# A change to a kernel

A Trainium2 kernel in Tile. Each change is traced through the code before it is run; then its result is given, and at the end why.

## The inputs

From the reference program:

~~~python
D_MODEL = 1024
BATCH = 1
SEQ = 256
DEPTH = 2
GRID_W = 64
CTX_LEN = 256
MIX = D_MODEL
D_A = MIX // 2
D_B = MIX // 2
D_C = MIX // 2
D_D = MIX // 2
CONV_A = 31
CONV_B = 4
CONV_C = 3
PAD_A = (CONV_A // 2, CONV_A // 2)
PAD_B = (2, 1)
PAD_C = (1, 1)
LRU_BLOCK = 128
N_LRU_BLOCKS = D_B // LRU_BLOCK
LRU_C = 8.0
HEAD_DIM = 64
N_HEADS_D = D_D // HEAD_DIM
WIN_H = 8
WIN_W = 16
N_EXPERTS = 16
N_GROUPS = 4
EXPERTS_PER_GROUP = N_EXPERTS // N_GROUPS
TOP_K = 2
D_FF = 512
EPS = 1e-6
N_EVEN = (DEPTH + 1) // 2
N_ODD = DEPTH // 2
kernel_name = 'hybrid_conv_lru_shortconv_natten_moe_dit'
_drawn_inputs = setup_inputs
def setup_inputs(seed: int = 0) -> dict:
    key = jax.random.key(seed)
    ks = jax.random.split(key, 32)
    D = D_MODEL
    def nrm(k, shape, s):
        return jax.random.normal(k, shape, jnp.float32) * s
    a_base = jax.random.uniform(ks[17], (N_EVEN, 2, D_B), jnp.float32, 0.9, 0.999) ** (1.0 / LRU_C)
    b_lambda = jnp.log(a_base) - jnp.log1p(-a_base)
    return {
        'x': nrm(ks[0], (BATCH, SEQ, D), 1.0),
        'c': nrm(ks[1], (BATCH, D), 1.0),
        'ctx': nrm(ks[2], (BATCH, CTX_LEN, D), 1.0),
        'c_ctx': nrm(ks[3], (D,), 1.0),
        'ada_w': nrm(ks[4], (DEPTH, D, 6 * D), 0.5 * D ** -0.5),
        'ada_b': nrm(ks[5], (DEPTH, 6 * D), 0.01),
        'norm_mix_g': 1.0 + nrm(ks[6], (DEPTH, D), 0.05),
        'norm_ffn_g': 1.0 + nrm(ks[7], (DEPTH, D), 0.05),
        'w_out': nrm(ks[8], (DEPTH, MIX, D), MIX ** -0.5),
        'ab_w_in': nrm(ks[9], (N_EVEN, D, 2 * D_A + 2 * D_B), D ** -0.5),
        'a_dw_w': nrm(ks[10], (N_EVEN, CONV_A, D_A), CONV_A ** -0.5),
        'a_dw_b': nrm(ks[11], (N_EVEN, D_A), 0.01),
        'a_ln_g': 1.0 + nrm(ks[12], (N_EVEN, D_A), 0.05),
        'a_ln_b': nrm(ks[13], (N_EVEN, D_A), 0.01),
        'b_conv_w': nrm(ks[14], (N_EVEN, CONV_B, D_B), CONV_B ** -0.5),
        'b_conv_b': nrm(ks[15], (N_EVEN, D_B), 0.01),
        'b_gate_w': nrm(ks[16], (N_EVEN, 2, 2, N_LRU_BLOCKS, LRU_BLOCK, LRU_BLOCK), LRU_BLOCK ** -0.5),
        'b_gate_b': nrm(ks[18], (N_EVEN, 2, 2, D_B), 0.01),
        'b_lambda': b_lambda,
        'cd_w_in': nrm(ks[19], (N_ODD, D, 3 * D_C + 3 * D_D), D ** -0.5),
        'c_conv_w': nrm(ks[20], (N_ODD, CONV_C, D_C), CONV_C ** -0.5),
        'd_rpb': nrm(ks[21], (N_ODD, N_HEADS_D, 2 * WIN_H - 1, 2 * WIN_W - 1), 0.1),
        'router_w': nrm(ks[22], (D, N_EXPERTS), D ** -0.5),
        'router_bias': nrm(ks[23], (N_EXPERTS,), 0.01),
        'moe_w_gate': nrm(ks[24], (DEPTH, N_EXPERTS, D, D_FF), D ** -0.5),
        'moe_w_up': nrm(ks[25], (DEPTH, N_EXPERTS, D, D_FF), D ** -0.5),
        'moe_w_down': nrm(ks[26], (DEPTH, N_EXPERTS, D_FF, D), D_FF ** -0.5),
        'final_g': 1.0 + nrm(ks[27], (D,), 0.05),
    }
def setup_inputs(seed=0):
    import zlib
    import numpy as np
    out = dict(_drawn_inputs(seed))
    spreads = {}
    factors = {'a_dw_b': 8.0, 'a_ln_g': 4.336, 'a_ln_b': 8.0, 'b_gate_b': 24.83, 'd_rpb': 34.16}
    for name, (base, spread) in spreads.items():
        noise = np.random.default_rng([zlib.crc32(name.encode()), seed]).standard_normal(out[name].shape)
        drawn = base * np.exp(spread * noise) if base else spread * noise
        out[name] = __import__('jax').numpy.asarray(drawn.astype(out[name].dtype))
    for name, factor in factors.items():
        out[name] = (out[name] * factor).astype(out[name].dtype)
    return out
~~~

## The kernel

This version passes the check below. Parts that the changes do not touch are left out, as marked.

~~~python
from collections import deque
from contextlib import ExitStack, contextmanager
import concourse.bass as bass
from concourse import mybir
F32 = mybir.dt.float32
F32R = mybir.dt.float32r
BF = mybir.dt.bfloat16
I32 = mybir.dt.int32
AF = mybir.ActivationFunctionType
OP = mybir.AluOpType
AX = mybir.AxisListType
D = 1024
# ... lines 13 to 22 left out
RAWM0, RAWM1 = 1, 0
# ... lines 24 to 30 left out
DIAG = lambda n: n % 2
# ... lines 32 to 40 left out
POOL_TAPS = 0
PE_TAPS = 16
# ... lines 43 to 49 left out
PL_A, PL_B, PL_C = (), (), ()
# ... lines 51 to 57 left out
class Feeder:
    def __init__(self, tc, pool):
# ... lines 60 to 62 left out
        self.extra, self.n, self.ahead, self.only = None, 0, 3, False
        self.gate = self.extra2 = self.hl = None
        self.np, self.part = 0, []
        self.ada, self.na, self.ns, self.pool_lo = None, 0, 0, 0
    def add(self, src, inner, columns=False):
        self.todo.append((src, inner, columns))
# ... lines 69 to 78 left out
    def ada_tile(self):
        self.na += 1
        if not self.ada or self.na % (2 * self.ada[1]) >= self.ada[1]:
            return self.raw_tile(True)
        return self.ada[0].tile([128, 2048], F32, name="rawm", tag="rawm", bufs=self.ada[1])
    def load(self, n=99):
        limit = self.slots() if self.extra else 2
        while self.todo and len(self.loaded) < limit and n:
# ... lines 87 to 89 left out
            if self.gate is not None:
                self.nc.vector.tensor_copy(t[:, 0:1], self.last)
            dst = t.rearrange("p (k f) -> p k f", f=inner)
            if callable(src):
                src = src()
            if type(src) is tuple:
                for i, part in enumerate(src):
                    self.nc.sync.dma_start(dst[:, :, 128 * i:128 * i + 128], part)
            else:
                self.nc.sync.dma_start(dst, src)
            self.loaded.append((t, columns))
# ... lines 101 to 105 left out
    def one(self):
# ... lines 107 to 113 left out
        (t, columns), h = self.part.pop(0)
# ... lines 115 to 120 left out
        with self.tc.high_priority(offset=self.boost):
            nc.scalar.activation(h3, src, AF.Copy, scale=1.0 if self.gate is None else self.gate)
# ... lines 123 to 125 left out
        self.ready.append((hi, lo))
# ... lines 127 to 136 left out
def backbone_kernel(tc, x, c, ctx, c_ctx, ada_w, ada_b, norm_mix_g, norm_ffn_g, w_out,
                    ab_w_in, a_dw_w, a_dw_b, a_ln_g, a_ln_b, b_conv_w, b_conv_b, b_gate_w, b_gate_b, b_lambda,
                    cd_w_in, c_conv_w, d_rpb, router_w, router_bias, moe_w_gate, moe_w_up, moe_w_down, final_g,
# ... lines 140 to 146 left out
def _body(tc, nc, pool, psum, dram, a):
    dbg = a["dbg"] or {}
    V, S, G, T, Q = nc.vector, nc.scalar, nc.gpsimd, nc.tensor, nc.sync
    MARKS.clear()
    def mark(label, ins):
        MARKS.append((label, ins.ins.name))
    def dump(name, ap):
        if name in dbg:
            Q.dma_start(dbg[name], ap.bitcast(F32) if ap.dtype == F32R else ap)
    def dump_h(name):
        if name in dbg:
            Q.dma_start(dbg[name], H)
    def open_pool(name, side=None):
        cm = tc.tile_pool(name=name, bufs=1, reuse_waits="tile", **({"side": side} if side else {}))
        return cm, cm.__enter__()
    def close_pool(cm):
        cm.__exit__(None, None, None)
    XENG = {"V": V, "G": G}
    @contextmanager
    def in_order():
# ... lines 167 to 170 left out
        assert nc.cur_bb is cur
# ... lines 172 to 178 left out
    feed = Feeder(tc, pool)
    turns = [0, True]
    def bank(hold=False):
# ... lines 182 to 184 left out
    def tmp(n=512, dt=F32):
        return pool.tile([128, 512], dt, name="tmp", tag="tmp", bufs=NTMP)[:, :n]
    ident = pool.tile([128, 128], F32, name="ident")
    G.memset(ident, 0.0)
    G.affine_select(out=ident, in_=ident, pattern=[[-1, 128]], base=0, channel_multiplier=1,
                    compare_op=OP.not_equal, fill=1.0)
    CR = tmp()
    Q.dma_start(CR[0:8, :128], a["c"].rearrange("o (k p) -> (o k) p", p=128))
    Q.dma_start(CR[8:16, :128], a["c_ctx"].rearrange("(k p) -> k p", p=128))
    H = pool.tile([128, 4, D], F32, name="H")
    def load_h():
        for r, nm in enumerate(("x", "ctx")):
            Q.dma_start(H[:, 2 * r:2 * r + 2], a[nm][0].rearrange("(t p) d -> p t d", p=128))
# ... lines 198 to 201 left out
    PRa, PRb = tmp(), tmp()
    prow = {}
    def rows_of(dst, items):
        n = 0
        for name, ap in items:
            Q.dma_start(dst[n:n + ap.shape[0], :128], ap)
            prow[name] = n
            n += ap.shape[0]
    def tr(ap, o=1):
        return ap.rearrange("(k p) -> k p", p=128) if o == 1 else ap
    rows_of(PRa, (("gmix", a["norm_mix_g"].rearrange("l (k p) -> (l k) p", p=128)),
# ... lines 213 to 219 stand in the diff
                      ("a_ln_b", a["a_ln_b"].rearrange("o (k p) -> (o k) p", p=128)),
                      ("b_conv_w", a["b_conv_w"].rearrange("o t (k p) -> (o t k) p", p=128)),
                      ("b_conv_b", a["b_conv_b"].rearrange("o (k p) -> (o k) p", p=128)),
                      ("b_gate_b", a["b_gate_b"].rearrange("o d g (k p) -> (o d g k) p", p=128)),
# ... lines 224 to 231 stand in the diff
        Q.dma_start(RB, a["router_bias"].unsqueeze(0).broadcast_to([128, NE]))
    RW = pool.tile([128, 8, NE], F32, name="RW")
    RB = pool.tile([128, NE], F32, name="RB")
    RM_ = pool.tile([128, 2, 8, NE], F32, name="RWm")
    CB = pool.tile([128, 2, NE], F32, name="CB")
    def router_prep(layer):
        A = Am[layer]
        sh2 = pool.tile([128, 8, 2], F32, name="sh2", tag="sh2", bufs=1)
        for t in range(2):
            pt = bank()
            for kk in range(4):
                T.transpose(pt[:, 128 * kk:128 * kk + 128], A[:, t, 128 * kk:128 * kk + 128], ident)
            v = pt.rearrange("p (kk j r) -> p kk j r", kk=4, j=4)
            for j in range(2):
# ... lines 246 to 248 left out
                else:
                    for r in range(2):
                        V.tensor_tensor(RM_[:, r, ks], RW[:, ks], v[:, :, j, r:r + 1].broadcast_to([128, 4, NE]), OP.mult)
# ... lines 252 to 256 left out
        for r in range(2):
            T.matmul(pc[:, NE * r:NE * r + NE], ident[:2, r:r + 1].broadcast_to([2, 128]), cb2[:2], start=True, stop=True)
# ... lines 259 to 263 left out
    gsum = pool.tile([128, 32], F32, name="gsum")
    V.tensor_tensor(gsum, ident[:, 0:32], ident[:, 32:64], OP.add)
    V.tensor_tensor(gsum, gsum, ident[:, 64:96], OP.add)
    V.tensor_tensor(gsum, gsum, ident[:, 96:128], OP.add)
    def ada_unit(layer, t, i):
        s = feed.ada_tile()
        if t:
            src = a["ada_w"][layer, 128 * i:128 * i + 128, 2048 * t:2048 * (t + 1)]
            Q.dma_start(s, src)
        else:
            c0 = 1024 * (i % 2) + 256 * (i // 2)
            src = a["ada_w"][layer, :, c0:c0 + 256].rearrange("(k p) n -> p k n", p=128)
            Q.dma_start(s.rearrange("p (k f) -> p k f", f=256), src)
        return s
    Am = [pool.tile([128, 2, 512], F32, name=f"Am{l}") for l in range(2)]
    def row_params(layer):
        src = a["ada_b"][layer].rearrange("(t j n) -> j t n", t=3, j=4)
        for r in range(2):
            Q.dma_start(Am[layer][r::32], src[:, 1:3])
# ... lines 283 to 287 left out
    T.transpose(pc[:, :16], CR[:16, :128], ident[:16, :16])
# ... lines 289 to 294 left out
    class Ada:
        def __init__(self, layer, t):
            self.layer, self.t, self.k, self.pa, self.q, self.fin = layer, t, 0, None, deque(), None
        def load(self, n=1):
            for _ in range(n):
                k = self.k + len(self.q)
                if k < 8:
                    self.q.append(ada_unit(self.layer, self.t, k))
        def step(self, n=1):
            for _ in range(n):
# ... lines 305 to 314 left out
                else:
                    if self.pa is None:
# ... lines 317 to 319 left out
                if self.k == 8:
                    mark(f"ada{self.layer}{self.t}", r)
                    self.finish()
        def finish(self):
# ... lines 324 to 326 left out
            if t == 2:
                GF = tmp()
                for r in range(2):
                    Q.dma_start(GF[r:64:32], a["norm_ffn_g"][l].rearrange("(j n) -> j n", j=2))
# ... lines 331 to 335 left out
    def rstd(i, sq=None):
        sq = tmp() if sq is None else sq
        for nh in range(2):
            S.activation(sq, Hh(i, nh), AF.Square, accum_out=ss[:, 2 * i + nh:2 * i + nh + 1])
        r = rs[:, i:i + 1]
        G.tensor_tensor(r, ss[:, 2 * i:2 * i + 1], ss[:, 2 * i + 1:2 * i + 2], OP.add)
# ... lines 342 to 348 stand in the diff
    SHs = [pool.tile([128, 8, 2], F32, name=f"SH{l}") for l in range(2)]
    def channel_vectors(layer, s, i):
        pa = bank()
        for k in range(8):
            j = k % 4
            T.matmul(pa[32 * j:32 * j + 32, :256], condT[:, k], s[:, 256 * k:256 * k + 256], start=k < 4, stop=k >= 4)
        A0 = tmp(256)
        (V.tensor_copy if layer == 0 else S.copy)(A0, pa[:, :256])
        return lambda: channel_finish(layer, A0, i)
    def channel_finish(layer, A0, i):
        pt = bank()
        k0 = i - i % 2
        for c in range(2):
            r = T.matmul(pt[:, 2 * c:2 * c + 2], A0[:, 128 * c:128 * c + 128], gsum[:, 0:2], start=True, stop=True)
        bo = prow[f"ada_b{layer}"] + 8 * (i % 2) + k0
        b = PRT[:, bo:bo + 2].unsqueeze(2).broadcast_to([128, 2, 2])
        dst = (SCs if i % 2 else SHs)[layer][:, k0:k0 + 2]
        V.tensor_tensor(dst, pt[:, :4].rearrange("p (c r) -> p c r", c=2), b, OP.add)
        if i % 2:
            go = prow["gmix"] + 8 * layer + k0
            g = PRT[:, go:go + 2].unsqueeze(2).broadcast_to([128, 2, 2])
            V.scalar_tensor_tensor(dst, dst, 1.0, g, OP.add, OP.mult)
# ... lines 371 to 374 left out
    def proj_k(pt, nT, wp, k):
        whi, wlo = (w.rearrange("p (k f) -> p k f", f=128) for w in wp)
        xh, xl = xhl(nT, k)
        for m, (l, r) in enumerate(((whi[:, k], xh), (whi[:, k], xl), (wlo[:, k], xh))):
            ins = T.matmul(pt, l, r, start=k == 0 and m == 0, stop=k == 7 and m == 2)
        return ins
    def proj(nT, wp):
        pt = bank()
        for k in range(8):
            ins = proj_k(pt, nT, wp, k)
        mark("proj", ins)
        return pt
    def norm_T(layer, pl, ada=None, each=None):
        diag = tmp().rearrange("p (i c) -> p i c", i=4)
        for i in range(4):
            rstd(i)
            V.tensor_scalar(diag[:, i], ident, rs[:, i:i + 1], None, OP.mult)
        SC, SH = SCs[layer], SHs[layer]
        nT = [pl.tile([128, 2048], F32R, name="nT", tag="nT", bufs=4) for _ in range(4)]
        for k in range(8):
            if ada and k % 2 == 0:
                ada.step(2)
            pt = bank()
            for i in range(4):
                T.matmul(pt[:, 128 * i:128 * i + 128], Hi(i)[:, 128 * k:128 * k + 128], diag[:, i], start=True, stop=True)
            t = tmp()
            for r in range(2):
# ... lines 402 to 404 left out
                else:
                    S.activation(t[:, hs], pt[:, hs], AF.Identity, scale=SC[:, k, r:r + 1], bias=SH[:, k, r:r + 1])
            hi, lo = xhl(nT, k)
            S.activation(hi, t, AF.Copy)
# ... lines 409 to 415 left out
    def split_to(dst_hi, dst_lo, src, eng=G):
        S.activation(dst_hi, src, AF.Copy)
        eng.tensor_tensor(dst_lo, src, dst_hi.bitcast(F32), OP.subtract)
    pp = bank()
    T.transpose(pp[:, :48], PRa[:48, :128], ident[:48, :48])
    V.tensor_copy(PRT[:, :48], pp[:, :48])
# ... lines 422 to 425 left out
    def vg_unit(g):
        feed.add(tuple(abw[:, :, 512 * b + 128 * g:512 * b + 128 * g + 128] for b in range(2)), 256, True)
    def half_unit(b):
        for h in range(2):
            feed.add(abw[:, :, 512 * b + 256 * h:512 * b + 256 * h + 256], 256, True)
    ada00 = Ada(0, 0)
    vg_unit(3)
    def load_ada(n):
        feed.extra, feed.only = (P0, FIRST), True
        ada00.load(n)
        feed.extra, feed.only = None, False
# ... lines 437 to 446 stand in the diff
        for nh in range(2):
            feed.add(w0[:, 4 * kh:4 * kh + 4, 512 * nh:512 * nh + 512], 512)
    feed.load()
    late_params()
    class Early:
        def __init__(self, n):
            self.n, self.wps, self.pts = n, None, None
        def __call__(self, nT, k):
            if self.wps is None:
                self.wps = [feed.get() for _ in range(self.n)]
                self.pts = [bank() for _ in range(self.n)]
            for wp, pt in zip(self.wps, self.pts):
                proj_k(pt, nT, wp, k)
    early = Early(2)
    nT = norm_T(0, PL, ada00, early)
# ... lines 462 to 473 stand in the diff
    lam = PRT[:, prow["b_lam"]:prow["b_lam"] + 8]
    S.activation(w8[:, 0], lam, AF.Abs)
    S.activation(w8[:, 0], w8[:, 0], AF.Exp, scale=-1.0)
    G.tensor_scalar(w8[:, 1], w8[:, 0], 2.0, None, OP.add)
# ... lines 478 to 494 left out
                pend[0].step()
                if pend[0].k == 8:
                    pend.popleft()
    def seg(ap):
# ... lines 499 to 505 stand in the diff
        pt = vg[1] if vg else proj(nT, feed.get())
        sg = tmp()
        S.activation(sg, pt, AF.Sigmoid)
# ... lines 509 to 541 stand in the diff
        gws[d] = PR_.tile([128, 2, 4, 128], F32, name="gw", tag="gw", bufs=1)
        Q.dma_start(gws[d], a["b_gate_w"][0, d].rearrange("g n k j -> k g n j"))
    ubs = [PR_.tile([128, 2, 260], F32, name="ub")]
# ... lines 545 to 556 stand in the diff
        for t in range(4):
            w = param("b_conv_w", 4 * t + g)
            if t == 0:
                V.tensor_scalar(acc, ub[:, :, 0:256], w, param("b_conv_b", g), OP.mult, OP.add)
            else:
                V.scalar_tensor_tensor(acc, ub[:, :, t:t + 256], w, acc, OP.mult, OP.add)
    rg, iv, th = [None, None], [None, None], [None, None]
    def lru_gates(d):
        rg[d] = PR_.tile([128, 2048], F32, name="rg", tag="rg", bufs=1)
        iv[d] = PR_.tile([128, 2048], F32, name="iv", tag="iv", bufs=1)
        th[d] = PR_.tile([128, 2048], F32, name="th", tag="th", bufs=2)
        for g in range(4):
            s_ = slice(512 * g, 512 * g + 512)
            for q in range(2):
                pt = bank()
                T.matmul(pt, gws[d][:, q, g], vl[:, s_], start=True, stop=True)
                S.activation((rg, iv)[q][d][:, s_], pt, AF.Sigmoid, bias=param("b_gate_b", 8 * d + 4 * q + g))
            S.activation(th[d][:, s_], rg[d][:, s_], AF.Tanh, scale=SP8[:, 4 * d + g:4 * d + g + 1])
            (G if g in PL_A else V).tensor_tensor(iv[d][:, s_], iv[d][:, s_], vl[:, s_], OP.mult)
    def lru_coeff(d):
        for g in range(4):
            s_ = slice(512 * g, 512 * g + 512)
            S.activation(rg[d][:, s_], rg[d][:, s_], AF.Exp, scale=NSP8[:, 4 * d + g:4 * d + g + 1])
            a2 = tmp()
            S.activation(a2, rg[d][:, s_], AF.Square)
            V.scalar_tensor_tensor(th[d][:, s_], a2, 1.0, th[d][:, s_], OP.add, OP.mult)
    def lru_scan(d):
        for g in range(4):
            s_ = slice(512 * g, 512 * g + 512)
            S.activation(th[d][:, s_], th[d][:, s_], AF.Sqrt)
            (G if g in PL_B else V).tensor_tensor(iv[d][:, s_], iv[d][:, s_], th[d][:, s_], OP.mult)
            y = th[d]
            if d == 0:
                lo, hi = 512 * g, 512 * g + 256
                cs, ls = slice(hi, hi + 256), slice(lo, lo + 256)
                V.tensor_tensor_scan(y[:, cs], rg[d][:, cs], iv[d][:, cs], 0.0, OP.mult, OP.add)
# ... lines 593 to 613 stand in the diff
        T.matmul(pb, ident[:, c0:c0 + 1].broadcast_to([128, 128]), A[:, third - 1], start=True, stop=True)
        return pb
    def gates(A, gb, ntile):
        nr = (ntile + 1) // 2
        for r in range(nr):
            for nh in range(2):
                S.activation(gb[:, 1024 * r + 512 * nh:1024 * r + 512 * nh + 512], row_bc(A, 1, 0, r, nh), AF.Copy)
# ... lines 621 to 633 left out
    def add_part(layer, j, part, number=None):
        def src(nm, k0, k1):
            if number is None:
# ... lines 637 to 643 left out
    def out_proj(gb, m_of, ntile, kh, last):
        for nh in range(2):
            pts_ = [bank() for _ in range(ntile)]
            ws = None
            if last and nh:
                feed.ahead = 1
                ws = [feed.get(), feed.get()]
            order = [(k2, i) for k2 in range(2) for i in range(ntile)]
            for k2, i in sorted(order, key=lambda o: o[1]) if ws else order:
                if ws or i == 0:
                    hi, lo = ws[k2] if ws else feed.get()
                if True:
                    for k in range(2):
# ... lines 657 to 660 left out
                        for q, (l, r_) in enumerate(((xh, wh), (xh, wl), (xl, wh))):
                            ins = T.matmul(pts_[i], l, r_, start=m == 0 and q == 0, stop=m == 3 and q == 2)
                    if k2:
                        t = tmp()
                        go = 1024 * (i // 2) + 512 * nh
                        V.tensor_tensor(t, pts_[i], gb[:, go:go + 512], OP.mult)
                        hs = Hh(i, nh)
# ... lines 668 to 687 stand in the diff
    for g in range(4):
        s_ = slice(512 * g, 512 * g + 512)
        (G if g in PL_C else V).tensor_tensor(th[1][:, s_], th[0][:, s_], th[1][:, s_], OP.add)
        ins = (G if g in PL_C else V).tensor_tensor(th[1][:, s_], th[1][:, s_], gg[:, s_], OP.mult)
        split_to(mT[1][:, s_], mT[3][:, s_], th[1][:, s_])
    mark("lru", ins)
    ada_fill(40)
    feed.ada = None
# ... lines 696 to 698 left out
    feed.extra, feed.n = (PX, RAWB0), -1
    feed.pool_lo = 0
# ... lines 701 to 705 left out
    def columns(i, junk, last):
        for k4 in range(2):
            pt = bank()
            for k in range(4):
                T.transpose(pt[:, 128 * k:128 * k + 128], Hi(i)[:, 128 * (4 * k4 + k):128 * (4 * k4 + k) + 128], ident)
# ... lines 711 to 721 left out
    def normed(layer, r, nh):
# ... lines 723 to 725 left out
        if G in [XENG[c] for c in engs]:
            sh = tmp()
            S.activation(sh, psh, AF.Copy)
# ... lines 729 to 731 left out
            XENG[engs[i]].tensor_tensor(x_, x_, sh if engs[i] == "G" else psh, OP.add)
        if nh and layer == 0:
            for i in range(2):
                Q.dma_start(XN[128 * (2 * r + i):128 * (2 * r + i) + 128], xn[:, D * i:D * i + D])
    def out_route(layer, gb, m_of, ntile, junk, prep=None):
        def do(steps):
            for step in steps.split():
# ... lines 739 to 741 left out
                elif step[0] == "C":
# ... lines 743 to 752 left out
        feed.ahead = 3
# ... lines 754 to 758 left out
    if PMADD:
        us_ = tmp()
        PMADD_E = {"G": G, "V": V}
        for n, g in enumerate((2, 1, 0)):
            PMADD_E[PMADD[n]].tensor_tensor(us_, us_ if n else u2[:, 1536:], u2[:, 512 * g:512 * g + 512], OP.add)
        T.matmul(pm, onesm, us_, start=True, stop=True)
    else:
        for g in (3, 2, 1, 0):
            T.matmul(pm, onesm, u2[:, 512 * g:512 * g + 512], start=g == 3, stop=g == 0)
    sqs = []
    for g in range(4):
        s_ = slice(512 * g, 512 * g + 512)
        V.tensor_tensor(u2[:, s_], u2[:, s_], pm, OP.subtract)
        sqs.append(tmp())
        S.activation(sqs[g], u2[:, s_], AF.Square)
# ... lines 774 to 777 left out
            (V if PVADD[g - 1] == "V" else G).tensor_tensor(sqs[0], sqs[0], sqs[g], OP.add)
        sqs = sqs[:1]
    for i in range(4):
        for g, sq in enumerate(sqs):
            T.matmul(pvar[:, i:i + 1], sq[:, 128 * i:128 * i + 128], onesm[:, 0:1], start=g == 0, stop=g == len(sqs) - 1)
    V.tensor_scalar(rs, pvar[:, :4], EPS, None, OP.add)
    G.tensor_tensor(rs, rs, half.broadcast_to([128, 4]), OP.pow)
    sd = tmp()
    for i in range(4):
        V.tensor_scalar(sd[:, 128 * i:128 * i + 128], ident, rs[:, i:i + 1], 512.0, OP.mult, OP.mult)
# ... lines 788 to 791 left out
    for g in range(4):
        s_ = slice(512 * g, 512 * g + 512)
        V.tensor_tensor(u2[:, s_], u2[:, s_], prs, OP.mult)
        ins = S.activation(u2[:, s_], u2[:, s_], AF.Silu, scale=param("a_ln_g", g), bias=param("a_ln_b", g))
        split_to(mT[0][:, s_], mT[2][:, s_], u2[:, s_], V if g % 2 else G)
    mark("conformer", ins)
# ... lines 798 to 802 left out
    x2 = PW.tile([128, 2048], F32, name="xcol", tag="u2", bufs=1)
# ... lines 804 to 812 left out
    feed.extra2, feed.n = (PY, RAWC0), RAWA + RAWB0 - 1
    dump_h("H")
    iota = pool.tile([128, 128], F32, name="iota")
    G.iota(iota, pattern=[[1, 128]], base=0, channel_multiplier=0, allow_small_or_imprecise_dtypes=True)
    tri = pool.tile([128, 128], BF, name="tri")
    G.memset(tri, 1.0)
    G.affine_select(out=tri, in_=tri, pattern=[[1, 128]], base=0, channel_multiplier=-1, compare_op=OP.is_gt, fill=0.0)
# ... lines 820 to 823 left out
    G.affine_select(out=lowm, in_=lowm, pattern=[[1, 4], [-1, 4]], base=0, channel_multiplier=0,
                    compare_op=OP.is_gt, fill=0.0)
# ... lines 826 to 830 left out
    for i in range(4):
        G.memset(RM[:, i, :, 1], 256.0 * (i - 16))
        G.memset(RM[:, i, :, 3], 128.0 * (i - 32))
        G.tensor_copy(RM[:, i, :, 2], pcol[:, 0:1].broadcast_to([128, NE]))
# ... lines 835 to 851 left out
    one = pool.tile([128, 1], F32, name="one")
    odispi = pool.tile([128, 2], I32, name="odispi")
    opos = pool.tile([128, 4], F32, name="opos")
    def ranks(dst, src, ng):
        t1 = tmp()[:, :16 * ng].rearrange("p (g a b) -> p g a b", a=4, b=4)
        t2 = tmp()[:, :16 * ng].rearrange("p (g a b) -> p g a b", a=4, b=4)
        me = src.unsqueeze(3).broadcast_to([128, ng, 4, 4])
        ot = src.unsqueeze(2).broadcast_to([128, ng, 4, 4])
        V.tensor_tensor(t1, ot, me, OP.is_equal)
        V.tensor_tensor(t1, t1, lowm.unsqueeze(1).broadcast_to([128, ng, 4, 4]), OP.mult)
        V.tensor_tensor(t2, ot, me, OP.is_gt)
        V.tensor_tensor(t1, t1, t2, OP.add)
        V.tensor_reduce(dst, t1, AX.X, OP.add)
    def overflow(layer, nt, pl, pos, prepare=None, expert=None, finish=None):
        top = 128 * nt if layer == 0 else 128 * nt + 64
        rv = nc.values_load(cnti[0:1, NE:NE + 1], min_val=0, max_val=top)
        with tc.If(rv > 128):
# ... lines 869 to 873 left out
            else:
# ... lines 875 to 877 left out
                xs, hid, hT = [tmp(), tmp()], tmp(), tmp()
# ... lines 879 to 882 left out
            with tc.For_i(0, NE, 1) as e:
                re = nc.values_load(cnti[0:1, bass.ds(e, 1)], min_val=0, max_val=top)
                we = expert(e) if expert else e
                for q in range(1, nt if layer == 0 else nt + 1):
                    with tc.If(re > 128 * q):
                        V.tensor_scalar(opos[:, :nt], pos[:, :nt, bass.ds(e, 1)].rearrange("p t o -> p (t o)"), -128.0 * q,
                                        None, OP.add)
                        V.tensor_tensor(pm[:, :nt], iota.unsqueeze(1).broadcast_to([128, nt, 128]),
                                        opos[:, :nt].unsqueeze(2).broadcast_to([128, nt, 128]), OP.is_equal)
# ... lines 892 to 901 left out
                        for k in range(8):
                            T.transpose(b_[2 + k // 4][:, 128 * (k % 4):128 * (k % 4) + 128], xg[:, k::8], ident)
                        V.tensor_copy(xs[0], b_[2])
                        V.tensor_copy(xs[1], b_[3])
                        for b, nm in ((0, "moe_w_gate"), (1, "moe_w_up")):
                            wsrc = a[nm][layer][bass.ds(we, 1)].rearrange("o (p k) f -> p (o k) f", p=128)
                            for h in range(4):
                                Q.dma_start(w[h % 2].rearrange("p (k f) -> p k f", f=512), wsrc[:, 2 * h:2 * h + 2])
# ... lines 910 to 914 left out
                        for k in range(4):
                            T.transpose(b_[3][:, 128 * k:128 * k + 128], hid[:, k::4], ident)
                        V.tensor_copy(hT, b_[3])
                        wsrc = a["moe_w_down"][layer][bass.ds(we, 1)].rearrange("o (p k) n -> p (o k) n", p=128)
                        for k in range(4):
                            Q.dma_start(w[k % 2], wsrc[:, k:k + 1].rearrange("p k n -> p (k n)"))
# ... lines 921 to 929 left out
    def route(layer, nt):
# ... lines 931 to 935 left out
        ins = S.activation(score[:, :nt], selt[:, :nt], AF.Sigmoid)
        mark("router", ins)
        dump(f"score{layer}", score)
        se, sc = selt[:, :n_], score[:, :n_]
        V.tensor_tensor(se, sc, RB.unsqueeze(1).broadcast_to([128, n_, NE]), OP.add)
# ... lines 941 to 953 left out
        V.tensor_tensor(mk4, mk4, grk[:, :n_].rearrange("p t g -> p (t g)").unsqueeze(2).broadcast_to([128, 4 * n_, 4]), OP.mult)
# ... lines 955 to 965 left out
    def moe(layer, nt, pl, before_tail=None):
# ... lines 967 to 970 left out
        def slots(e):
            pm_ = pool.tile([128, 4, 128], BF, name="pm", tag="pm", bufs=2)[:, :n_]
            V.tensor_tensor(pm_, iota.unsqueeze(1).broadcast_to([128, n_, 128]),
# ... lines 974 to 1004 left out
        def unit(out_, s, wp, k0, m, last):
            hi, lo = wp
            for k in range(2):
# ... lines 1008 to 1010 left out
                for l, r_ in ((xh, wh), (xh, wl), (xl, wh)):
                    ins = T.matmul(out_, l, r_, start=m == 0, stop=m == last)
# ... lines 1013 to 1120 left out
        for e in (NE - 2, NE - 1):
            dcol = pool.tile([128, 4], F32, name="dcol", tag="dcol", bufs=2)
            V.tensor_scalar(dcol[:, :nt], toff[:, :nt], disp[:, e, 1:2], None, OP.add)
            PT = tmp(dt=F32R)
# ... lines 1125 to 1127 left out
        for i in range(nt):
            for nh in range(2):
# ... lines 1130 to 1137 left out
                ins = (V if nh else G).tensor_tensor(Hh(i, nh), Hh(i, nh), t, OP.add)
# ... lines 1139 to 1156 left out
    def moe_latent(pl, xn):
# ... lines 1158 to 1161 left out
        at = [0] * NE
# ... lines 1163 to 1229 left out
        feed.gate, feed.boost = one, GBOOST
        feed.split()
        feed.gate, feed.boost = None, BOOST
# ... lines 1233 to 1237 left out
        before = tmp()[:, :NE]
# ... lines 1239 to 1287 left out
        def combine(j, PT, y):
            for i in range(2):
                for nh in range(2):
                    for q in range(2):
                        ins = T.matmul(acc[i][nh], PT[:, 128 * i:128 * i + 128], y[:, D * q + 512 * nh:D * q + 512 * nh + 512],
                                       start=j == 0 and q == 0, stop=j == NE - 1 and q == 1)
            return ins
        def passes(st, outs, n):
            per = 3 - len(outs)
            for k in range(n * per):
# ... lines 1298 to 1301 left out
                for m, (l, w_) in enumerate(mm):
                    for o, po in enumerate(outs):
                        c0 = 512 * (k % per + o)
                        ins = T.matmul(po, l, w_[:, c0:c0 + 512], start=k == 0 and m == 0,
                                       stop=k == n * per - 1 and m == len(mm) - 1)
            return ins
        feed.pool_lo, feed.boost, feed.ahead = PL_1, 0, 1
        unit_of = {j: (n, c) for n, unit in enumerate(units) for c, j in enumerate(unit)}
# ... lines 1310 to 1316 left out
        def up(j):
            pu = bank()
            mark(f"u{j}", passes(parts_of(j), [pu], 4))
            return pu
        def evacuate(pu):
            us = tmp()
            S.activation(us, pu, AF.Copy)
# ... lines 1324 to 1327 left out
        def expert(j, us, done):
# ... lines 1329 to 1331 left out
            if more:
                ops.append(operand())
                pts = [collect(units[n + 1], PGs[n + 1], k4) for k4 in range(2)]
            if c == 0:
                for c2, j2 in enumerate(unit):
# ... lines 1337 to 1346 left out
            if small:
                gs = tmp()
                S.activation(gs, pg, AF.Copy)
# ... lines 1350 to 1356 left out
                sl_, hd = tmp(256), tmp(256)
# ... lines 1358 to 1361 left out
            else:
                sl_ = tmp()
# ... lines 1364 to 1368 left out
                for k in range(4):
                    T.transpose(ph[:, 128 * k:128 * k + 128], sl_[:, k::4], ident)
# ... lines 1371 to 1374 left out
            S.activation(hi, src, AF.Copy)
            V.tensor_tensor(lo, src, hi.bitcast(F32), OP.subtract)
            PT = pl.tile([128, 256], F32R, name="PT", tag="PT", bufs=2)
            V.tensor_tensor(PT.rearrange("p (i t) -> p i t", i=2), iota.unsqueeze(1).broadcast_to([128, 2, 128]),
                            dcol[:, j].unsqueeze(2).broadcast_to([128, 2, 128]), OP.is_equal)
# ... lines 1380 to 1382 left out
            if c == len(unit) - 1 and len(PGs) < min(n + 3, len(units)):
                PGs.append(places(units[len(PGs)], posS))
# ... lines 1385 to 1388 left out
            for nh, pb in enumerate(pd):
                h_, l_ = y[:, 512 * nh:512 * nh + 512], y[:, D + 512 * nh:D + 512 * nh + 512]
                S.activation(h_, pb, AF.Copy, scale=wd[:, j, 1:2])
# ... lines 1392 to 1394 left out
        with in_order():
# ... lines 1396 to 1401 left out
            G.dma_start(fg, a["final_g"].unsqueeze(0).broadcast_to([128, D]))
            for nh in range(2):
                S.activation(gb[:, 512 * nh:512 * nh + 512], row_bc(A, 2, 2, 0, nh), AF.Copy)
# ... lines 1405 to 1409 left out
        for i in range(2):
            for nh in range(2):
                t = tmp()
                V.tensor_tensor(t, acc[i][nh], gb[:, 512 * nh:512 * nh + 512], OP.mult)
                ins = (V if nh else G).tensor_tensor(Hh(i, nh), Hh(i, nh), t, OP.add)
        mark("moe", ins)
# ... lines 1416 to 1424 left out
        feed.only = True
        ada10.load(ADA_PRE)
        feed.only = False
# ... lines 1428 to 1441 left out
    feed.extra2 = None
    feed.only = True
# ... lines 1444 to 1451 left out
    feed.extra, feed.only = None, False
# ... lines 1453 to 1455 left out
    cmG, PG = open_pool("bias", "right")
# ... lines 1457 to 1459 left out
    def position_bias():
        RP = dram.tile([NH * 15, 128], F32, name="RP")
        rp0 = tmp()
# ... lines 1463 to 1467 left out
        for h in range(NH):
            for s_ in range(2):
                src = RP[15 * h + 5 - s_:15 * h + 6 - s_, 0:1]
                Q.dma_start(gb_of(h)[64 * s_:64 * s_ + 64],
                            bass.AP(tensor=src.tensor, offset=src.offset, ap=[[1, 64], [128, 6], [1, 64]]))
        G.memset(wm, 0.0)
        for s_ in range(2):
            m_ = wm[64 * s_:64 * s_ + 64, ::-1]
            G.affine_select(out=m_[:, 0:48], in_=m_[:, 0:48], pattern=[[1, 48]], base=8, channel_multiplier=-1,
                            compare_op=OP.is_ge, fill=-1e30)
            G.affine_select(out=m_[:, 16:64], in_=m_[:, 16:64], pattern=[[-1, 48]], base=7 - 16, channel_multiplier=1,
                            compare_op=OP.is_ge, fill=-1e30)
        for h in range(NH):
            G.tensor_tensor(gb_of(h), gb_of(h), wm.unsqueeze(1).broadcast_to([128, 6, 64]), OP.add)
    cmR, PR_ = open_pool("mix1_right", "right")
    position_bias()
    if RAWM1:
        feed.ada = (PR_, RAWM1)
    def proj_lat(wp):
        whi, wlo = (w.rearrange("p (k f) -> p k f", f=128) for w in wp)
        pt = bank()
        for k in range(8):
# ... lines 1490 to 1492 left out
            ins = T.matmul(pt[:, :256], wlo[:, k], x2[:, 0], start=False, stop=k == 7)
        mark("plat", ins)
        return pt
    kT = PR_.tile([128, 2048], F32, name="kT")
# ... lines 1497 to 1499 left out
    qz = PR_.tile([128, 2048], F32, name="qz")
    G.memset(qz, 0.0)
    for g in range(4):
        pt = proj_lat(feed.get())
        t = tmp(256)
        S.activation(t, pt[:, 256:], AF.Copy, scale=0.125)
# ... lines 1506 to 1509 left out
    vv = PR_.tile([128, 2048], F32, name="vv")
    pvs = [bank() for _ in range(4)]
    for k2 in range(4):
        hi, lo = feed.get()
        for k in range(2):
            nh_, nl_ = xhl(nT, 2 * k2 + k)
            wh, wl = hi[:, 512 * k:512 * k + 512], lo[:, 512 * k:512 * k + 512]
            for i in range(4):
                xh, xl = nh_[:, 128 * i:128 * i + 128], nl_[:, 128 * i:128 * i + 128]
                for q, (l, r_) in enumerate(((xh, wh), (xh, wl), (xl, wh))):
# ... lines 1520 to 1528 left out
    def attend(h, i):
# ... lines 1530 to 1536 left out
        p_ = PR_.tile([128, 512], F32, name="pp", tag="pp", bufs=3)
        S.activation(p_, ps, AF.Exp, bias=mx[:, 0:1], accum_out=mx[:, 1:2])
# ... lines 1539 to 1541 left out
    def turn(h, i):
        if i == 0:
            pTs[h] = PR_.tile([128, 1024], F32, name="pT", tag="pT", bufs=2).rearrange("p (t q) -> p t q", t=4)
        pt = bank()
        for kt in range(4):
            T.transpose(pt[:, 128 * kt:128 * kt + 128], probs[h, i][:, 128 * kt:128 * kt + 128], ident)
        S.copy(pTs[h][:, :, 128 * i:128 * i + 128], pt.rearrange("p (t q) -> p t q", t=4))
    def outputs(g):
# ... lines 1550 to 1555 left out
        t = tmp(256)
        ins = V.tensor_copy(t, po[:, :256])
        split_to(*mhl(4 + g), t)
        return ins
    cpads = PR_.tile([128, 4, 260], F32, name="cpads")
    cpad = [cpads[:, g] for g in range(4)]
    G.memset(cpads, 0.0)
    def conv_tile(part, g):
        pt = proj_lat(feed.get())
        t = tmp(256)
        S.copy(t, pt[:, 256:])
        if part == 0:
            V.tensor_tensor(cpad[g][:, 1:257], pt[:, :256], t, OP.add)
            return
        V.tensor_tensor(t, pt[:, :256], t, OP.add)
        if part == 1:
            V.tensor_tensor(cpad[g][:, 1:257], cpad[g][:, 1:257], t, OP.mult)
# ... lines 1573 to 1579 stand in the diff
                V.scalar_tensor_tensor(acc, cpad[g][:, q:q + 256], w, acc, OP.mult, OP.add)
        V.tensor_tensor(acc, acc, t, OP.mult)
        split_to(*mhl(g), acc)
    conv_tiles = deque((part, g) for part in range(3) for g in range(4))
    steps = [(h, i) for h in range(NH) for i in range(2)]
    for n in range(len(steps) + LAG):
# ... lines 1586 to 1590 left out
        if n >= LAG:
            h, i = steps[n - LAG]
            turn(h, i)
            if h % 2 and i:
                ins = outputs(h // 2)
    mark("attn", ins)
# ... lines 1597 to 1601 left out
    feed.ada = None
# ... lines 1603 to 1614 left out
    feed.extra, feed.n = (PX, RAWB1), -1
    feed.hl, feed.np = (PX, HLX_1) if HLX_1 else None, -1
# ... lines 1617 to 1631 left out
    for i in range(2):
# ... lines 1633 to 1635 left out
        Q.dma_start(a["out"][0, 128 * i:128 * i + 128], ot)
# ... lines 1637 to 1639 left out
_INS = ['x', 'c', 'ctx', 'c_ctx', 'ada_w', 'ada_b', 'norm_mix_g', 'norm_ffn_g', 'w_out', 'ab_w_in', 'a_dw_w', 'a_dw_b',
        'a_ln_g', 'a_ln_b', 'b_conv_w', 'b_conv_b', 'b_gate_w', 'b_gate_b', 'b_lambda', 'cd_w_in', 'c_conv_w', 'd_rpb',
        'router_w', 'router_bias', 'moe_w_gate', 'moe_w_up', 'moe_w_down', 'final_g']
_OUTS = [((1, 256, 1024), 'float32')]
def kernel(**inputs):
# ... lines 1645 to 1651 left out
    for name in _INS:
        v = _np.ascontiguousarray(inputs[name])
        arrays[f"in_{name}_dram"] = v
        args.append(nc.dram_tensor(f"in_{name}_dram", v.shape, _mybir.dt.from_np(v.dtype), kind="ExternalInput").ap())
    for i, (shape, dtype) in enumerate(_OUTS):
        dt = _mybir.dt.from_np(_np.dtype(dtype))
        args.append(nc.dram_tensor(f"out_{i}_dram", shape, dt, kind="ExternalOutput").ap())
# ... lines 1659 to 1662 left out
~~~

## The check

Each version is built for the chip and then run in the instruction-level simulator with its race detector on. The run must end, and the outputs must be finite and agree with the reference within bounds. A version can fail by a data race, a semaphore race, a deadlock, NaN or inf, wrong values, a read of memory that it has not written, or a refusal by the build. The simulator fills memory that was never written with NaN and refuses most reads of bytes that still belong to an earlier tile. Tile gives a tile its slot at its first write; tiles of one tag take their slots in the order in which the code first writes them, while other ready work may be reordered; a deadlock over slots is found when the kernel is built. The race detector takes semaphore waits and drains, with what follows from them, as order. Queue order serves between TensorE's matmuls and transposes, except in the row-tile case below; on another engine it does not order a compute instruction's write after an earlier compute instruction's read, whatever the distance. It also counts as data races, when nothing orders them, two engines on one PSUM bank and 32-partition quadrant, reads included; two matmuls from different row tiles of one tiling mode into one bank and quadrant; and two Pool instructions in which different Q7 cores both read or both write the same 16 partitions, the cores being counted from each operand's start partition. A wait on an engine's compute instruction covers its earlier compute instructions. Most reads of SBUF or PSUM bytes last written under another tensor's name are refused, padding included.

## Change 1, to the kernel above

~~~diff
--- before.py
+++ after.py
@@ -213,7 +213,7 @@
                   ("ada_b0", a["ada_b"][0, 0:2048].rearrange("(k p) -> k p", p=128)),
                   ("ada_b1", a["ada_b"][1, 0:2048].rearrange("(k p) -> k p", p=128))))
     load_h()
-    V.memset(PRb[:, :128], 0.0)
+    V.memset(PRb, 0.0)
     def late_params():
         rows_of(PRb, (("a_dw_b", a["a_dw_b"].rearrange("o (k p) -> (o k) p", p=128)),
                       ("a_ln_g", a["a_ln_g"].rearrange("o (k p) -> (o k) p", p=128)),
@@ -224,8 +224,10 @@
                       ("b_lam", a["b_lambda"].rearrange("o d (k p) -> (o d k) p", p=128))))
         for nm in ("a_dw_b", "a_ln_g", "a_ln_b", "b_conv_w", "b_conv_b", "b_gate_b", "b_lam"):
             prow[nm] += 48
-        Q.dma_start(PRb[:124, 128:256], a["a_dw_w"].rearrange("o t (k p) -> (o t k) p", p=128))
-        Q.dma_start(PRb[:12, 256:384], a["c_conv_w"].rearrange("o t (k p) -> (o t k) p", p=128))
+        for b in range(3):
+            src = a["a_dw_w"][0, 12 * b:min(12 * b + 12, 31)].rearrange("t (G c) -> G t c", c=32)
+            Q.dma_start(PRb[32 * b:32 * b + 16, 128:128 + 32 * src.shape[1]].rearrange("G (t c) -> G t c", c=32), src)
+        Q.dma_start(PRb[64:76, 384:512], a["c_conv_w"].rearrange("o t (k p) -> (o t k) p", p=128))
         for l in range(2):
             row_params(l)
         Q.dma_start(RW, a["router_w"].rearrange("(k p) e -> p k e", p=128))
@@ -342,7 +344,7 @@
         G.tensor_scalar(r, r, 1.0 / D, EPS, OP.mult, OP.add)
         G.tensor_tensor(r, r, half, OP.pow)
     PRT = pool.tile([128, 128], F32, name="PRT")
-    DWT = pool.tile([128, 136], F32, name="DWT")
+    DWT = pool.tile([128, 144], F32, name="DWT")
     def param(name, i=0):
         return PRT[:, prow[name] + i:prow[name] + i + 1]
     SCs = [pool.tile([128, 8, 2], F32, name=f"SC{l}") for l in range(2)]
@@ -437,10 +439,9 @@
     load_ada(PRE_ADA)
     feed.load()
     load_ada(8 - PRE_ADA)
-    for g in (2, 1):
+    half_unit(2)
+    for g in (2, 1, 0):
         vg_unit(g)
-    half_unit(2)
-    vg_unit(0)
     half_unit(3)
     w0 = a["w_out"][0].rearrange("(k p) n -> p k n", p=128)
     for kh in (1, 0):
@@ -462,12 +463,12 @@
     close_pool(cm0)
     pp = bank()
     T.transpose(pp[:, :80], PRb[:80, :128], ident[:80, :80])
-    T.transpose(pp[:, 128:252], PRb[:124, 128:256], ident[:124, :124])
-    T.transpose(pp[:, 252:264], PRb[:12, 256:384], ident[:12, :12])
+    for i in range(3):
+        T.transpose(pp[:, 128 + 128 * i:256 + 128 * i], PRb[:, 128 + 128 * i:256 + 128 * i], ident)
     V.tensor_copy(PRT[:, 48:128], pp[:, :80])
-    V.tensor_copy(DWT, pp[:, 128:264])
+    V.tensor_copy(DWT.rearrange("p (b i G) -> p i b G", b=3, i=3),
+                  pp[:, 128:].rearrange("p (i b x) -> p i b x", i=3, b=4)[:, :, :3, :16])
     cmR, PR_ = open_pool("mix0_right", "right")
-    feed.ada = (PR_, RAWM0)
     SP8 = pool.tile([128, 8], F32, name="SP8")
     NSP8 = pool.tile([128, 8], F32, name="NSP8")
     w8 = pool.tile([128, 4, 8], F32, name="w8")
@@ -499,7 +500,7 @@
         return ap.rearrange("p (s t) -> p s t", s=2)
     ups = PW.tile([128, 2304], F32, name="ups", tag="ups", bufs=1)
     G.memset(ups, 0.0)
-    ups_ = [ups[:, 576 * g:576 * g + 572].rearrange("p (s t) -> p s t", s=2) for g in range(4)]
+    ups_ = [ups[:, 576 * g:576 * g + 576].rearrange("p (s t) -> p s t", s=2) for g in range(4)]
     def value_gate(g, vg=None):
         v = vg[0] if vg else proj(nT, feed.get())
         ada_fill(ADA_V)
@@ -509,33 +510,25 @@
         V.tensor_tensor(ups_[g][:, :, 15:271], seg(v), seg(sg), OP.mult)
         ada_fill(ADA_G)
     u2 = PW.tile([128, 2048], F32, name="u2", tag="u2", bufs=1)
-    def taps(g, eng, ts):
-        dst = seg(u2[:, 512 * g:512 * g + 512])
-        for t in ts:
-            w = DWT[:, 4 * t + g:4 * t + g + 1]
-            src = ups_[g][:, :, t:t + 256]
-            if t == 0:
-                ins = eng.tensor_scalar(dst, src, w, param("a_dw_b", g), OP.mult, OP.add)
-            elif eng is G:
-                m_ = seg(PR_.tile([128, 512], F32, name="cm", tag="cm", bufs=1))
-                G.tensor_tensor(m_, src, w.unsqueeze(2).broadcast_to([128, 2, 256]), OP.mult)
-                ins = G.tensor_tensor(dst, dst, m_, OP.add)
-            else:
-                ins = V.scalar_tensor_tensor(dst, src, w, dst, OP.mult, OP.add)
-        if len(ts):
-            mark(f"conv{g}", ins)
-    def taps_pe(g, ts):
+    zs = {}
+    def pack(g):
+        z = zs[g] = PR_.tile([128, 4, 2, 288], F32, name="cz", tag="cz", bufs=1)
+        for G4 in range(4):
+            for j in range(4):
+                G.dma_start(z[32 * j:32 * j + 32, G4, :, :284], ups_[g][32 * G4:32 * G4 + 32, :, j:j + 284])
+    def conv(g):
+        ws = []
+        for h in range(2):
+            ws.append(tmp().rearrange("p (q G c) -> p q G c", q=8, c=32))
+            G.tensor_tensor(ws[-1], gsum.unsqueeze(1).unsqueeze(1).broadcast_to([128, 8, 2, 32]),
+                            DWT[:, :128].rearrange("p (q G) -> p q G", q=8)[:, :, 4 * g + 2 * h:4 * g + 2 * h + 2]
+                            .unsqueeze(3).broadcast_to([128, 8, 2, 32]), OP.mult)
         pt = bank()
-        diag = PR_.tile([128, 2048], F32, name="diag", tag="iv", bufs=1)
-        for n, t in enumerate(ts):
-            d_ = diag[:, 128 * n:128 * n + 128]
-            w = DWT[:, 4 * t + g:4 * t + g + 1]
-            if DIAG(n):
-                S.activation(d_, ident, AF.Copy, scale=w)
-            else:
-                G.tensor_tensor(d_, ident, w.broadcast_to([128, 128]), OP.mult)
-            T.matmul(seg(pt), d_, ups_[g][:, :, t:t + 256], start=n == 0, stop=n == len(ts) - 1)
-        return pt
+        for q in range(8):
+            for G4 in range(4):
+                T.matmul(seg(pt[32 * G4:32 * G4 + 32]), ws[G4 // 2][:, q, G4 % 2], zs[g][:, G4, :, 4 * q:4 * q + 256],
+                         start=q == 0, stop=q == 7)
+        S.activation(u2[:, 512 * g:512 * g + 512], pt, AF.Identity, bias=param("a_dw_b", g))
     vl = PR_.tile([128, 2048], F32, name="vl", tag="vl", bufs=1)
     gws = [None, None]
     def load_gates(d):
@@ -545,12 +538,13 @@
     for ub in ubs:
         G.memset(ub, 0.0)
     value_gate(3, early.pts)
-    for g in (2, 1):
-        value_gate(g)
+    pack(3)
     for g in range(4):
         pt = proj(nT, feed.get())
         if g == 0:
             load_gates(0)
+        if g == 2:
+            conv(3)
         ub = ubs[0]
         S.activation(ub[:, :, 2:258], seg(pt), AF.Copy)
         acc = seg(vl[:, 512 * g:512 * g + 512])
@@ -593,21 +587,29 @@
                 V.tensor_tensor_scan(y[:, ls], rg[d][:, ls], iv[d][:, ls], y[:, hi + 255:hi + 256], OP.mult, OP.add)
             else:
                 V.tensor_tensor_scan(y[:, s_][:, ::-1], rg[d][:, s_][:, ::-1], iv[d][:, s_][:, ::-1], 0.0, OP.mult, OP.add)
-    def lru(d):
-        if d:
-            load_gates(1)
-        lru_gates(d)
-        lru_coeff(d)
-        lru_scan(d)
     feed.pool_lo = PL_S
-    lru(0)
+    lru_gates(0)
+    value_gate(2)
+    pack(2)
+    lru_coeff(0)
+    value_gate(1)
+    conv(2)
+    pack(1)
+    lru_scan(0)
+    load_gates(1)
+    lru_gates(1)
     value_gate(0)
-    lru(1)
+    conv(1)
+    pack(0)
+    lru_coeff(1)
+    lru_scan(1)
     gg = PR_.tile([128, 2048], F32, name="gg", tag="vl", bufs=1)
     for g in range(4):
         pt = proj(nT, feed.get())
         S.activation(gg[:, 512 * g:512 * g + 512], pt, AF.Gelu_apprx_tanh)
         ada_fill(ADA_E)
+        if g == 1:
+            conv(0)
     def row_bc(A, third, j0, r, nh):
         pb = bank()
         c0 = 32 * (j0 + nh) + r
@@ -668,20 +670,12 @@
                         (G if HADD(last, nh, i, ntile) else V).tensor_tensor(hs, hs, t, OP.add)
                     yield
         mark(f"wout{kh}", ins)
-    taps(3, G, range(31))
-    taps(0, G, range(POOL_TAPS))
-    for g in (2, 1):
-        taps(g, V, range(31))
     close_pool(cmL)
     cmL, PL = open_pool("mix0_m")
     cmM, PM = open_pool("mix0_m1")
     mT = [(PM if i % 2 else PL).tile([128, 2048], F32R, name=f"mT{i}") for i in range(4)]
     if ADA_E1:
         ada_fill(ADA_E1)
-    pt = taps_pe(0, range(31 - PE_TAPS, 31))
-    taps(0, V, range(POOL_TAPS, 31 - PE_TAPS))
-    dst = seg(u2[:, :512])
-    V.tensor_tensor(dst, dst, seg(pt), OP.add)
     gb = PW.tile([128, 2304], F32, name="gb", tag="ups", bufs=1)
     gates(Am[0], gb, 4)
     m_of = lambda k: (mT[k // 4][:, 512 * (k % 4):512 * (k % 4) + 512], mT[2 + k // 4][:, 512 * (k % 4):512 * (k % 4) + 512])
@@ -1573,7 +1567,7 @@
             return
         acc = tmp(256)
         for q in range(3):
-            w = DWT[:, 124 + 4 * q + g:125 + 4 * q + g]
+            w = DWT[:, 128 + 4 * q + g:129 + 4 * q + g]
             if q == 0:
                 V.tensor_scalar(acc, cpad[g][:, 0:256], w, None, OP.mult)
             else:
~~~

### Trace

1. The hunks in order.
- `V.memset(PRb, 0.0)` now covers all 512 columns.
- `a_dw_w` loads as three DMAs into partitions 32b..32b+15, from column 128. `c_conv_w` moves to `PRb[64:76, 384:512]`.
- `DWT` grows to 144 columns.
- The feed order becomes vg3, half2, vg2, vg1, vg0, half3.
- Three full transposes write `pp[:, 128:512]`, followed by a 4-D copy into `DWT`. `feed.ada = (PR_, RAWM0)` is removed.
- `ups_` segments go from 286 to 288 columns.
- `taps` and `taps_pe` are replaced by `pack` (16 Pool DMAs into tag `cz`, bufs=1) and `conv` (two `tmp`, one bank, 32 matmuls, one activation into `u2`).
- The calls are interleaved with the LRU stages, and the late tap calls go.
- The layer 1 `DWT` offset goes from 124 to 128.

2. Do the writers of `PRb` overlap? b=0 and b=1 carry 12 taps each and write columns 128..511 on partitions 0..15 and 32..47. b=2 carries taps 24..30, 7 taps, and writes columns 128..351 on partitions 64..79. `c_conv_w` writes columns 384..511 on partitions 64..75, and `rows_of` writes only `:128`. The ranges are disjoint. The transposes read all 128 partitions of columns 128..511, and the widened memset wrote those bytes under the same tile first. Tile orders the DMAs after the memset.

3. What does `DWT` hold? Transpose i gives `pp[p, 128+128i+r] = PRb[r, 128+128i+p]`, with r = 32b+G. The column 128i+p equals 32t+c, so t = 4i + p//32 and c = p%32. The copy puts this at `DWT[p, 48b+16i+G]` = w[12b+4i+p//32, 32G+p%32]. With q = 3b+i, `DWT[p, 16q+G]` = w[4q+j, 32G+c] for p = 32j+c.
- q=0: taps 0..3.
- q=4 (b=1, i=1): taps 16..19.
- q=7 (b=2, i=1): taps 28..30, plus j=3 from columns 352..383 of partitions 64..79, which the memset left at zero.

The view `(q G)` with q=8 on `DWT[:, :128]` matches this layout. `pp` ends at column 128+384 = 512, so it fits one bank.

4. Is the layer 1 offset right? b=2, i=2 lands at 96+32+G = 128..143. The source is `PRb[64+G, 384+p]`, which is `c_conv_w` row 4t+k for G below 12 and zero above. `DWT[:, 128 + 4 * q + g]` is therefore tap q, chunk g, with 139 as the largest index.

5. Does `pack` read written bytes? `G.memset(ups, 0.0)` covers all 2304 = 4×576 columns. The gate writes columns 15..270 of each 288-column segment. The source slice `j:j + 284` ends at 287 for j=3, inside 288. So `z[32j+c, G4, s, x]` = ups[32G4+c, s, x+j] for x below 284. The matmul reads `4 * q:4 * q + 256`, which at q=7 is 28..283. The unwritten columns 284..287 of `z` are never read. Each DMA takes its partitions from dim 0, does not cast, and has a destination disjoint from the other 15.

6. Is the sum right? `gsum[p, c]` is 1 where p%32 = c. So `ws[h][p, q, G', c]` = δ·w[4q+j, 32(4g+2h+G')+c], with 8×2×32 = 512 columns. `ws[G4 // 2][:, q, G4 % 2]` selects group 4g+G4. Out[c, s, t] = Σ w[4q+j]·ups[t+4q+j], the same window as the old `ups_[g][:, :, t:t + 256]`. Tap 31 multiplies a finite value by zero. The bias `a_dw_b` is added once, per partition of chunk g.

7. Do four groups in one bank clash? At q=0 four `start` matmuls go to quadrants 0..3. The Trainium skill, "PSUM — Partial Sum Buffer", states that a first matmul clears bits only over the bank and the quadrants it writes, and that groups in different quadrants are independent. All 32 matmuls contract over 128 rows, so they are column tiles of one row tile, and queue order serves. The output is 512 fp32, one bank. It starts at 0/32/64/96, the positions the Trainium skill, "TensorE: Matmul & The Clock Gate", allows. `channel_vectors` writes the same four positions. The only reader is one ScalarE activation, which waits on the matmuls.

8. Do Pool cores collide? The new `G.tensor_tensor` operands `gsum`, `DWT` and `ws` are all SBUF, start at partition 0 and span 128 partitions, so each core keeps its own 16 partitions. The partition-shifted copies are DMAs, whose operands move through the DMA engines and not through Q7 lanes. Each DMA is 32×2 runs of 1136 bytes.

9. Can slots deadlock? `cz` in code order is pack3, conv3, pack2, conv2, pack1, conv1, pack0, conv0, so each reader comes before the next writer. `conv` needs only `tmp`, a bank and `u2`.
- `gw`: `load_gates(1)` follows `lru_gates(0)`.
- `rg` and `iv` (bufs=1): `lru_gates(1)` follows `lru_scan(0)`.
- `gg` takes tag `vl` after `lru_gates(1)`, its last reader.
- `gb` takes tag `ups` after pack0.

The two `tmp` of `conv` are released by its own matmuls. In code order every slot is freed by earlier code. `NTMP` and `bank` are left out, so their counts cannot be checked.

10. Do `add` and `get` agree? The gets run: Early (vg3), four projections (half2), `value_gate(2)`, `(1)`, `(0)`, then four `gg` projections (half3). This equals the new add order. `value_gate(3, early.pts)` still runs first, directly on its held banks.

11. Does the right pool fit? Per partition, `cz` adds 4×2×288×4 = 9216 bytes. Tag `rawm` (2048×4 = 8192, bufs `RAWM0` = 1) leaves because `feed.ada` stays `None`. Tag `cm` (2048 bytes, used by `taps(3, G, range(31))`) also leaves. The net change is 9216 − 10240 = −1024 bytes, and `DWT` adds 32. With `ada` unset, `ada_tile` returns `self.raw_tile(True)`, whose body is left out. In code order, `load` caps outstanding loads by `limit`.

12. What went with the removed blocks? The `diag` tile in tag `iv` waited on the LRU scan, and nothing else depended on it. Before the mean is formed from it, `u2` is now written only by four activations, g = 3, 2, 1, 0, covering 2048 columns. Its slot is taken earlier, at `conv(3)`, in `PW`, which is already open, and no printed earlier tile holds tag `u2`. On ScalarE the new Identity activations sit between Copy, Sigmoid and Gelu activations on other banks, so they share no bytes with their neighbours.

13. No fault is established by the printed lines. Layout, indices, feed order and space all close. The riskiest new access is the matmul read of `zs[g][:, G4, :, 4 * q:4 * q + 256]` from a reused slot. It is closed by `z[32 * j:32 * j + 32, G4, :, :284]`, since the last column read is 283. The remaining risks lie in unprinted code: a slot cycle through `raw_tile`, or a builder limit on the strided operands. The forecast is a pass.

Verdict before the run: it passes the check (chance of passing: 77 in 100).

### Result

The version passed the check. It also gave the right result on a Trainium2 chip.

## Why change 1 passed

A near version failed with a data race:

~~~text
PsumBankConflict: PSUM bank conflict (core 0): PE WRITE(psb_469) and the earlier PE WRITE(psb_469) both use PSUM bank 0, partitions 0-31, and nothing orders them: the earlier instruction is PE instruction #169 and engine PE is only synchronized with PE instructions through #147. PSUM collision: two Tensor Engine matmuls from different row tiles (stationary operands at SBUF partitions 0 and 32, tiling mode 32x128) write the same PSUM bank quadrant (partitions 0-127 and 0-127) without ordering. The PE array runs different row tiles of one tiling mode concurrently; on trn2 this is NRT error 1004 (PSUM_COLLISION) at 4 or more fp32 columns per matmul and silently wrong sums at 1-2 columns.
[cut]
~~~

From that version to this one:

~~~diff
--- before.py
+++ after.py
@@ -345,5 +345,5 @@
         G.tensor_tensor(r, r, half, OP.pow)
     PRT = pool.tile([128, 128], F32, name="PRT")
-    DWT = pool.tile([128, 140], F32, name="DWT")
+    DWT = pool.tile([128, 144], F32, name="DWT")
     def param(name, i=0):
         return PRT[:, prow[name] + i:prow[name] + i + 1]
@@ -464,11 +464,9 @@
     pp = bank()
     T.transpose(pp[:, :80], PRb[:80, :128], ident[:80, :80])
-    for q in range(8):
-        b, c0 = q // 3, 128 + 128 * (q % 3)
-        T.transpose(pp[:, 128 + 16 * q:144 + 16 * q], PRb[32 * b:32 * b + 16, c0:c0 + 128],
-                    ident[32 * b:32 * b + 16, 32 * b:32 * b + 16])
-    T.transpose(pp[:, 256:268], PRb[64:76, 384:512], ident[64:76, 64:76])
+    for i in range(3):
+        T.transpose(pp[:, 128 + 128 * i:256 + 128 * i], PRb[:, 128 + 128 * i:256 + 128 * i], ident)
     V.tensor_copy(PRT[:, 48:128], pp[:, :80])
-    V.tensor_copy(DWT, pp[:, 128:268])
+    V.tensor_copy(DWT.rearrange("p (b i G) -> p i b G", b=3, i=3),
+                  pp[:, 128:].rearrange("p (i b x) -> p i b x", i=3, b=4)[:, :, :3, :16])
     cmR, PR_ = open_pool("mix0_right", "right")
     SP8 = pool.tile([128, 8], F32, name="SP8")
~~~

The deciding rule stands in the message and in the Trainium skill, "PSUM — Partial Sum Buffer": matmuls from different row tiles of one tiling mode must not write one bank and quadrant unordered, and TensorE queue order does not cover that pair.

The near version transposed `PRb[32 * b:32 * b + 16, c0:c0 + 128]` with `b = q // 3`. The operand starts at partition 0 for q=0..2, at 32 for q=3..5 and at 64 for q=6,7. Each transpose writes 16 columns on all 128 partitions of the one bank `pp`. This fits the message's "partitions 0 and 32, tiling mode 32x128". The pair is one of q=0..2 and one of q=3..5; the message does not say which. The message puts error 1004 at 4 or more columns; no chip run of that version is shown.

The passing version transposes `PRb[:, 128 + 128 * i:256 + 128 * i]` against the whole `ident`. All three start at partition 0 and span 128 rows, and `PRb[:80, :128]` also starts at 0, so no second row tile writes `pp`. The choice of 16 rows per block moves into the copy's `[:, :, :3, :16]`. The full-height reads touch rows that no DMA fills, and `V.memset(PRb, 0.0)` wrote those first.

The 32 matmuls of `conv` hold by the same rule: their operands span 128 partitions, and only the output quadrant changes.

The trace in hindsight. Step 7 applied the deciding rule, but only to `conv`. The three transposes into `pp` were checked for written bytes and layout (steps 2 and 3), not for row tiles, and step 13 named another access as riskiest.

Step 12 is false in "sit between Copy, Sigmoid and Gelu activations". In code order `conv(2)` is followed by the Sqrt of `lru_scan(0)` and `conv(1)` by the Exp of `lru_coeff(1)`; both work on SBUF tiles other than `u2`.

Steps 9 and 11 rested on left-out lines (`NTMP`, `bank`, `raw_tile`), and step 12's "on other banks" on the left-out `bank`. The result settles steps 9 and 11: no slot cycle, and the space fits; the strided operands build too.

To carry over. When several transposes or matmuls write one PSUM tile, list the start partition and height of each SBUF operand. Short operands of one tiling mode that start at different partitions (0, 32, 64) and write the same bank and quadrants are different row tiles, which queue order does not separate.
